# PSUM bank placement of the transposed activations, and the RoPE source in the attention projection

A Trainium2 kernel in raw Bass, reviewed for correctness before it was run.

## The reference

~~~python
import math
import jax, jax.numpy as jnp
from jax import lax
import numpy as np
D_MODEL = 1024
BATCH = 1
SEQ = 256
DEPTH = 2
N_HEADS = 8
HEAD_DIM = D_MODEL // N_HEADS
ROT_DIM = HEAD_DIM // 4
ROPE_THETA = 500000.0
D_FF = ((8 * D_MODEL // 3 + 255) // 256) * 256
MOBA_BLOCK = 256
MOBA_TOPK = 3
MOBA_Q_CHUNK = 64
SB_Q_BLOCK = 128
N_A_LAYERS = DEPTH // 2
N_B_LAYERS = DEPTH - N_A_LAYERS
DEEPNORM_ALPHA = (2.0 * DEPTH) ** 0.25
DEEPNORM_BETA = (8.0 * DEPTH) ** -0.25
LN_EPS = 1e-5
N_SUB = 3
NEG_INF = -1e30
kernel_name = 'yoco_moba_stickbreak_macaron_deepnorm_adaln'
def layer_norm(x, g, b):
    xf = x.astype(jnp.float32)
    mu = jnp.mean(xf, axis=-1, keepdims=True)
    var = jnp.mean(jnp.square(xf - mu), axis=-1, keepdims=True)
    return ((xf - mu) * lax.rsqrt(var + LN_EPS) * g.astype(jnp.float32) + b.astype(jnp.float32)).astype(x.dtype)
def modulate(x, shift, scale):
    return x * (1.0 + scale[:, None, :]) + shift[:, None, :]
def post_norm_residual(x, y, gate, weight, g, b):
    return layer_norm(DEEPNORM_ALPHA * x + weight * (1.0 + gate[:, None, :]) * y, g, b)
def swiglu(h, w_in, w_out):
    g, u = jnp.split(h @ w_in, 2, axis=-1)
    return (jax.nn.silu(g) * u) @ w_out
def split_heads(t):
    b, s, _ = t.shape
    return t.reshape(b, s, N_HEADS, HEAD_DIM).transpose(0, 2, 1, 3)
def merge_heads(t):
    b, h, s, d = t.shape
    return t.transpose(0, 2, 1, 3).reshape(b, s, h * d)
def partial_rotary(t, pos):
    half = ROT_DIM // 2
    inv_freq = jnp.power(ROPE_THETA, -jnp.arange(half, dtype=jnp.float32) * 2.0 / ROT_DIM)
    ang = pos.astype(jnp.float32)[:, None] * inv_freq[None, :]
    cos = jnp.cos(ang)[None, None]
    sin = jnp.sin(ang)[None, None]
    tr = t[..., :ROT_DIM].astype(jnp.float32)
    t1, t2 = tr[..., :half], tr[..., half:]
    rot = jnp.concatenate([t1 * cos - t2 * sin, t2 * cos + t1 * sin], axis=-1).astype(t.dtype)
    return jnp.concatenate([rot, t[..., ROT_DIM:]], axis=-1)
def _moba_one_sequence(q_b, kb_b, vb_b, idx_b, k_own_b, v_own_b, own_mask, scale):
    h, qc, n_sel = idx_b.shape
    heads = jnp.arange(h)[:, None, None]
    kg = kb_b[heads, idx_b]
    vg = vb_b[heads, idx_b]
    s_sel = jnp.einsum('hqd,hqjkd->hqjk', q_b, kg).reshape(h, qc, -1).astype(jnp.float32) * scale
    s_own = jnp.einsum('hqd,hkd->hqk', q_b, k_own_b).astype(jnp.float32) * scale
    s_own = jnp.where(own_mask[None], s_own, NEG_INF)
    p = jax.nn.softmax(jnp.concatenate([s_sel, s_own], axis=-1), axis=-1).astype(vg.dtype)
    n_k = n_sel * MOBA_BLOCK
    p_sel = p[..., :n_k].reshape(h, qc, n_sel, MOBA_BLOCK)
    p_own = p[..., n_k:]
    return (jnp.einsum('hqjk,hqjkd->hqd', p_sel, vg)
            + jnp.einsum('hqk,hkd->hqd', p_own, v_own_b))
def moba_attention(q, k, v):
    b, h, s, dh = q.shape
    scale = dh ** -0.5
    n_full = s // MOBA_BLOCK
    kbar = k[:, :, :n_full * MOBA_BLOCK].reshape(b, h, n_full, MOBA_BLOCK, dh).astype(jnp.float32).mean(axis=3)
    outs = []
    for t0 in range(0, s, MOBA_Q_CHUNK):
        cur = t0 // MOBA_BLOCK
        own_lo = cur * MOBA_BLOCK
        own_hi = min(own_lo + MOBA_BLOCK, s)
        q_c = q[:, :, t0:t0 + MOBA_Q_CHUNK]
        k_own = k[:, :, own_lo:own_hi]
        v_own = v[:, :, own_lo:own_hi]
        own_mask = (own_lo + jnp.arange(own_hi - own_lo))[None, :] <= (t0 + jnp.arange(MOBA_Q_CHUNK))[:, None]
        n_sel = min(MOBA_TOPK, cur)
        if n_sel == 0:
            sc = jnp.einsum('bhqd,bhkd->bhqk', q_c, k_own).astype(jnp.float32) * scale
            p = jax.nn.softmax(jnp.where(own_mask[None, None], sc, NEG_INF), axis=-1).astype(v.dtype)
            outs.append(jnp.einsum('bhqk,bhkd->bhqd', p, v_own))
        else:
            gate = jnp.einsum('bhqd,bhnd->bhqn', q_c.astype(jnp.float32), kbar[:, :, :cur])
            _, idx = lax.top_k(gate, n_sel)
            kb = k[:, :, :cur * MOBA_BLOCK].reshape(b, h, cur, MOBA_BLOCK, dh)
            vb = v[:, :, :cur * MOBA_BLOCK].reshape(b, h, cur, MOBA_BLOCK, dh)
            o = lax.map(lambda a: _moba_one_sequence(a[0], a[1], a[2], a[3], a[4], a[5], own_mask, scale),
                        (q_c, kb, vb, idx, k_own, v_own))
            outs.append(o)
    return jnp.concatenate(outs, axis=2)
def stick_breaking_attention(q, k, v):
    b, h, s, dh = q.shape
    scale = dh ** -0.5
    outs = []
    for t0 in range(0, s, SB_Q_BLOCK):
        t1 = t0 + SB_Q_BLOCK
        z = jnp.einsum('bhqd,bhkd->bhqk', q[:, :, t0:t1], k[:, :, :t1]).astype(jnp.float32) * scale
        strict = jnp.arange(t1)[None, :] < (t0 + jnp.arange(SB_Q_BLOCK))[:, None]
        log_keep = jnp.where(strict, jax.nn.log_sigmoid(-z), 0.0)
        log_after = lax.cumsum(log_keep, axis=3, reverse=True) - log_keep
        w = jnp.where(strict, jnp.exp(jax.nn.log_sigmoid(z) + log_after), 0.0)
        outs.append(jnp.einsum('bhqk,bhkd->bhqd', w.astype(v.dtype), v[:, :, :t1]))
    return jnp.concatenate(outs, axis=2)
def setup_inputs(seed: int = 0) -> dict:
    key = jax.random.key(seed)
    ks = jax.random.split(key, 14)
    d, f = D_MODEL, D_FF
    nrm = jax.random.normal
    return {
        'x': nrm(ks[0], (BATCH, SEQ, d), jnp.float32),
        'c': nrm(ks[1], (BATCH, d), jnp.float32),
        'w_ada': nrm(ks[2], (DEPTH, d, 3 * N_SUB * d), jnp.float32) * (0.1 * d ** -0.5),
        'b_ada': nrm(ks[3], (DEPTH, 3 * N_SUB * d), jnp.float32) * 0.01,
        'ln_g': 1.0 + 0.02 * nrm(ks[4], (DEPTH, N_SUB, d), jnp.float32),
        'ln_b': 0.02 * nrm(ks[5], (DEPTH, N_SUB, d), jnp.float32),
        'w_ffn_in': nrm(ks[6], (DEPTH, 2, d, 2 * f), jnp.float32) * d ** -0.5,
        'w_ffn_out': nrm(ks[7], (DEPTH, 2, f, d), jnp.float32) * (f ** -0.5 * DEEPNORM_BETA),
        'w_qkv_a': nrm(ks[8], (N_A_LAYERS, d, 3 * d), jnp.float32) * d ** -0.5,
        'w_q_b': nrm(ks[9], (N_B_LAYERS, d, d), jnp.float32) * d ** -0.5,
        'w_kv_ada': nrm(ks[10], (d, 2 * d), jnp.float32) * (0.1 * d ** -0.5),
        'b_kv_ada': nrm(ks[11], (2 * d,), jnp.float32) * 0.01,
        'w_kv_b': nrm(ks[12], (d, 2 * d), jnp.float32) * d ** -0.5,
        'w_o': nrm(ks[13], (DEPTH, d, d), jnp.float32) * (d ** -0.5 * DEEPNORM_BETA),
    }
def reference(x, c, w_ada, b_ada, ln_g, ln_b, w_ffn_in, w_ffn_out, w_qkv_a, w_q_b,
              w_kv_ada, b_kv_ada, w_kv_b, w_o):
    b, s, d = x.shape
    pos = jnp.arange(s)
    cond = jax.nn.silu(c)
    k_sh = None
    v_sh = None
    for l in range(DEPTH):
        if l == N_A_LAYERS:
            kv_mod = (cond @ w_kv_ada + b_kv_ada).reshape(b, 2, d)
            kv = modulate(x, kv_mod[:, 0], kv_mod[:, 1]) @ w_kv_b
            k_sh, v_sh = jnp.split(kv, 2, axis=-1)
            k_sh = split_heads(k_sh)
            v_sh = split_heads(v_sh)
        mod = (cond @ w_ada[l] + b_ada[l]).reshape(b, 3 * N_SUB, d)
        h = modulate(x, mod[:, 0], mod[:, 1])
        x = post_norm_residual(x, swiglu(h, w_ffn_in[l, 0], w_ffn_out[l, 0]), mod[:, 2], 0.5, ln_g[l, 0], ln_b[l, 0])
        h = modulate(x, mod[:, 3], mod[:, 4])
        if l < N_A_LAYERS:
            q, k, v = jnp.split(h @ w_qkv_a[l], 3, axis=-1)
            q = partial_rotary(split_heads(q), pos)
            k = partial_rotary(split_heads(k), pos)
            y = moba_attention(q, k, split_heads(v))
        else:
            q = split_heads(h @ w_q_b[l - N_A_LAYERS])
            y = stick_breaking_attention(q, k_sh, v_sh)
        y = merge_heads(y) @ w_o[l]
        x = post_norm_residual(x, y, mod[:, 5], 1.0, ln_g[l, 1], ln_b[l, 1])
        h = modulate(x, mod[:, 6], mod[:, 7])
        x = post_norm_residual(x, swiglu(h, w_ffn_in[l, 1], w_ffn_out[l, 1]), mod[:, 8], 0.5, ln_g[l, 2], ln_b[l, 2])
    return x
_drawn_inputs = setup_inputs
def setup_inputs(seed=0):
    import zlib
    import numpy as np
    out = dict(_drawn_inputs(seed))
    spreads = {}
    factors = {'b_ada': 8.0, 'b_kv_ada': 8.0}
    for name, (base, spread) in spreads.items():
        noise = np.random.default_rng([zlib.crc32(name.encode()), seed]).standard_normal(out[name].shape)
        drawn = base * np.exp(spread * noise) if base else spread * noise
        out[name] = __import__('jax').numpy.asarray(drawn.astype(out[name].dtype))
    for name, factor in factors.items():
        out[name] = (out[name] * factor).astype(out[name].dtype)
    return out
~~~

## The kernel before

This version failed with a data race:

~~~text
PsumBankConflict: PSUM bank conflict (core 0): Activation READ(psum) and the earlier DVE READ(psum) both use PSUM bank 6, partitions 0-31, and nothing orders them: the earlier instruction is DVE instruction #27 and engine Activation is only synchronized with DVE instructions through #25. Two engines may not access one 2048-byte PSUM bank within the same 32-partition quadrant at the same time, reads included and whether or not their bytes overlap (here partitions 0-127 on DVE and 0-127 on Activation): the bank is one single-ported RAM per partition and the hardware does not arbitrate. On trn2 the NEFF runs to completion and NRT reports TRAINIUM_NC_ERROR_TYPE_PSUM_COLLISION (NRT_EXEC_COMPLETED_WITH_ERR, code 1004), a colliding read can return corrupted data and a colliding Activation or DVE write is mostly dropped; measured for every pairing of a PE write, an Activation read or write and a DVE read or write in one block, clean across quadrants and across banks. Order the two with a semaphore wait, or put them on different banks. (neuron-cc's scheduler fences such pairs, in a pass concourse does not run; Tile serializes the accesses to each PSUM bank.)
[cut]
~~~

Parts that the change does not touch are left out, as marked.

~~~python
from contextlib import ExitStack
import numpy as np
import concourse.bass as bass
from concourse import mybir
F32 = mybir.dt.float32
F32R = mybir.dt.float32r
BF16 = mybir.dt.bfloat16
ACT = mybir.ActivationFunctionType
ALU = mybir.AluOpType
AX = mybir.AxisListType
P = 128
D = 1024
SEQ = 256
KT = D // P
TT = SEQ // P
HEADS = 8
DH = D // HEADS
ROT = DH // 4
DFF = 2816
STEPS = DFF // 256
DEPTH = 2
ALPHA = (2.0 * DEPTH) ** 0.25
EPS = 1e-5
SCALE = DH ** -0.5
CH = 2048
RAW = 5
STAGED = 8
SPL = 4
MODS = 9
FFN_CHUNKS = 3 * STEPS
N_FFN = [0] * 4
N_FFN[0] = 0
N_QKV = N_FFN[0] + FFN_CHUNKS
N_WO = [N_QKV + 12, 0]
N_FFN[1] = N_WO[0] + 4
N_KV = N_FFN[1] + FFN_CHUNKS
N_FFN[2] = N_KV + 8
N_Q = N_FFN[2] + FFN_CHUNKS
N_WO[1] = N_Q + 4
N_FFN[3] = N_WO[1] + 4
N_ALL = N_FFN[3] + FFN_CHUNKS
KV = 2
ORDER = [(0, 0), (0, 1), (0, 3), (0, 4), (0, 6), (0, 7), (0, 2), (0, 5),
         (KV, 0), (KV, 1), (1, 0), (1, 1), (0, 8),
         (1, 3), (1, 4), (1, 6), (1, 7), (1, 2), (1, 5), (1, 8)]
UNITS = len(ORDER)
BIAS_AT = [{0: 0, KV: MODS, 1: MODS + 2}[layer] + j for layer, j in ORDER]
def unit(layer, j):
    return ORDER.index((layer, j))
H_OF = [(unit(0, 0), unit(0, 1), None),
# ... lines 51 to 56 left out
GATE_OF = [unit(0, 2), unit(0, 5), unit(0, 8), unit(1, 2), unit(1, 5), unit(1, 8)]
def kept(u):
    return sum(v not in GATE_OF for v in range(u + 1))
FIRST_UNIT = [unit(0, 3), unit(KV, 0), unit(1, 3), None]
START_PRODUCTS = (24, 24)
WAIT_PRODUCTS = 4
GATE_W = [0.5, 1.0, 0.5, 0.5, 1.0, 0.5]
C_ID, C_TRI, C_CAUSAL, C_STRICT, C_KEEP, C_COS, C_SIN = (
    0, 128, 256, 384, 512, 640, 704)
C_ALL = 768
NORM_OF_FFN = [0, 2, 3, 5]
LAST_CHUNK = [N_FFN[0] + FFN_CHUNKS - 1, N_WO[0] + 3, N_FFN[1] + FFN_CHUNKS - 1,
              N_FFN[2] + FFN_CHUNKS - 1, N_WO[1] + 3, N_FFN[3] + FFN_CHUNKS - 1]
H_OF_FFN = [0, 2, 4, 6]
H_AFTER_NORM = [1, 2, 3, 5, 6]
IN_PAIR = [[N_FFN[f] + (3 * s - 1 if s else 0) for s in range(STEPS)] for f in range(4)]
QKV_PAIRS = [N_QKV + 2 * i for i in range(6)]
KV_PAIRS = [N_KV + 2 * i for i in range(4)]
Q_PAIRS = [N_Q + 2 * i for i in range(2)]
PAIRS = IN_PAIR[0] + QKV_PAIRS + IN_PAIR[1] + KV_PAIRS + IN_PAIR[2] + Q_PAIRS + IN_PAIR[3]
PROJECTIONS = QKV_PAIRS + KV_PAIRS + Q_PAIRS
TURNED = QKV_PAIRS[:4] + KV_PAIRS[1:3] + Q_PAIRS
def tile_count(pairs, n, t):
    return 2 * pairs.index(n) + t + 1
def out_chunk(f, s):
    return N_FFN[f] + (3 * s + 4 if s < STEPS - 1 else FFN_CHUNKS - 1)
def build(nc, x, c, w_ada, b_ada, ln_g, ln_b, w_ffn_in, w_ffn_out, w_qkv_a, w_q_b,
          w_kv_ada, b_kv_ada, w_kv_b, w_o, consts, out):
    ctx = ExitStack()
    with ctx:
        def sb(name, shape, dt=F32):
            return ctx.enter_context(nc.sbuf_tensor(name, shape, dt))
        def sem(name):
            return ctx.enter_context(nc.semaphore(name))
# ... lines 91 to 135 left out
        ident_b, causal_b, strict_b = (masks[:, i, :] for i in range(3))
        cos_t = [cst[:, C_COS + ROT * t:C_COS + ROT * (t + 1)] for t in range(TT)]
        sin_t = [cst[:, C_SIN + ROT * t:C_SIN + ROT * (t + 1)] for t in range(TT)]
        silu_t = [tmp[:, 1024:1280], tmp[:, 0:256]]
        a_full = [tmp[:, 1280:1536], tmp[:, 256:512]]
        prob = tmp[:, 0:768].rearrange("p (j t) -> p j t", j=2)
        stick = tmp[:, :].rearrange("p (j t) -> p j t", j=4)
        sp_t = gate[:, 0:768].rearrange("p (j t) -> p j t", j=2)
        q_tok = [h_full[:, 4 * t:4 * t + 4, :].rearrange("p k n -> p (k n)") for t in range(TT)]
        rope_cos = tmp[:, 1024:1152].rearrange("p (g r) -> p g r", g=4)
        rope_sin = tmp[:, 1152:1280].rearrange("p (g r) -> p g r", g=4)
        z = qT[:, :, :].rearrange("p (t h) s -> p t (h s)", t=TT)
        h_fulls = [h_full[:, :, :], tmp[:, 0:1024].rearrange("p (k t) -> p k t", k=KT)]
        psum = ctx.enter_context(nc.psum_tensor("psum", [P, 8, 512], F32))
        gu = [psum[:, 0, :], psum[:, 1, :]]
        misc = [psum[:, 2, :], psum[:, 3, :]]
        misc2 = psum[:, 2:4, :].rearrange("p b n -> p (b n)")
        y = [psum[:, 4 + i, :] for i in range(4)]
        y_tok = [psum[:, 4 + 2 * t:6 + 2 * t, :].rearrange("p b n -> p (b n)") for t in range(TT)]
        tr_bank = [misc, y[0:2]]
        start_bank = [y[2:4], y[0:2]]
        raw_in = [sem(f"raw_in{i}") for i in range(RAW)]
        w_hi_ready = sem("w_hi_ready")
        w_lo_ready = sem("w_lo_ready")
        w_used = sem("w_used")
        ada_in = [sem(f"ada_in{i}") for i in range(2)]
        staged_in = [sem(f"staged_in{i}") for i in range(STAGED + 1)]
        bias_in = sem("bias_in")
        acc_steps = sem("acc_steps")
        unit_out = sem("unit_out")
        mod_ready = sem("mod_ready")
        second_half_kept = sem("second_half_kept")
        masks_ready = sem("masks_ready")
# ... lines 169 to 176 left out
        ln_row_in = sem("ln_row_in")
        turned = sem("turned")
        h_act = sem("h_act")
        h_dve = sem("h_dve")
# ... lines 181 to 202 left out
        out_done = sem("out_done")
        rope_done = sem("rope_done")
        score_ready = sem("score_ready")
        nmax_ready = sem("nmax_ready")
        exp_done = sem("exp_done")
        prob_ready = sem("prob_ready")
        probT_ready = sem("probT_ready")
        probT_kept = sem("probT_kept")
        pv_ready = sem("pv_ready")
        yT_hi_ready = sem("yT_hi_ready")
        yT_lo_ready = sem("yT_lo_ready")
        z_ready = sem("z_ready")
        abs_done = sem("abs_done")
        expn_done = sem("expn_done")
        ln1p_done = sem("ln1p_done")
        keepsum_ready = sem("keepsum_ready")
        stick_ready = sem("stick_ready")
        weight_ready = sem("weight_ready")
        def bank_of(i):
            return start_bank if i in (0, 4) else tr_bank
        block = ctx.enter_context(nc.Block())
        def rows_by_tile(w):
            return w.rearrange("(k p) n -> p k n", p=P)
        def ada_view(w):
            return w.rearrange("(p k) n -> p k n", k=8)
        def inner_chunk(slot, w, start, half):
            to = slot.rearrange("p (k g n) -> p k g n", k=4, g=2)
            rows = rows_by_tile(w)[:, 4 * half:4 * half + 4, :]
            return [(to[:, :, g, :], rows[:, :, start + g * DFF:start + g * DFF + 256]) for g in range(2)]
        def columns_chunk(slot, w, start, half):
            to = slot.rearrange("p (k n) -> p k n", k=4)
            rows = rows_by_tile(w)[:, 4 * half:4 * half + 4, start:start + 512]
            return [(to[:, 2 * i:2 * i + 2, :], rows[:, 2 * i:2 * i + 2, :]) for i in range(2)]
        def rows_chunk(slot, w, start):
            to = slot.rearrange("p (j n) -> p j n", j=2)
            return [(to[:, j:j + 1, :], rows_by_tile(w[start + j * P:start + (j + 1) * P, :])) for j in range(2)]
        def staged(m):
            if m < 3:
                return (qT, kT, v_sb)[m][:, :, :].rearrange("p a n -> p (a n)").rearrange("p (k n) -> p k n", k=2)
            if m < 5:
                return ada[:, m - 3, :, :]
            return raw[:, m - 3, :].rearrange("p (k n) -> p k n", k=2)
        def slot_of(n):
            return raw[:, n % RAW, :]
        @block.sync
        def _(sp):
            def load(n, parts):
# ... lines 250 to 253 left out
                for dst, src in parts:
                    sp.dma_start(dst, src).then_inc(raw_in[n % RAW], 16)
            def load_ffn(f):
                w_in, w_out = w_ffn_in[f // 2, f % 2], w_ffn_out[f // 2, f % 2]
# ... lines 258 to 277 left out
            for m in range(STAGED):
                dst = staged(m)
                src = ada_view(w_ada[0])[:, 2 * (m % 4):2 * (m % 4) + 2, D * (m // 4):D * (m // 4 + 1)]
                if m < STAGED - 1:
                    sp.dma_start(dst, src).then_inc(staged_in[m], 16)
                else:
                    sp.dma_start(dst[:, 0, :], src[:, 0, :]).then_inc(staged_in[m], 16)
                    sp.dma_start(dst[:, 1, :], src[:, 1, :]).then_inc(staged_in[m + 1], 16)
                if m == 3:
                    sp.dma_start(cst[:, 0:P], consts[:, 0:P]).then_inc(cst_in, 16)
            for t in range(TT):
                sp.dma_start(x_sb[:, t, :], x[0, t * P:(t + 1) * P, :]).then_inc(x_in, 16)
            load_ffn(0)
            load_pairs(QKV_PAIRS, w_qkv_a[0], (0, D, 512, D + 512, 2 * D, 2 * D + 512))
# ... lines 292 to 298 left out
            for t in range(TT):
                for half in range(2):
                    sp.wait_ge(x_ready, 2 * 5 + 2 * t + half + 1)
                    cols = slice(half * (D // 2), (half + 1) * (D // 2))
                    sp.dma_start(out[0, t * P:(t + 1) * P, cols], x_sb[:, t, cols]).then_inc(out_done, 16)
            sp.wait_ge(out_done, 64)
        @block.gpsimd
        def _(pool):
            def load_unit(u):
                layer, j = ORDER[u]
                w, b = (w_kv_ada, b_kv_ada) if layer == KV else (w_ada[layer], b_ada[layer])
                if u in GATE_OF:
                    g = GATE_OF.index(u)
                    if g:
                        pool.wait_ge(acc_steps, 8 * GATE_OF[g - 1] + 1)
                    else:
                        pool.wait_ge(set_up, 1)
                    pool.dma_start(bias0[0:1, :], b[j * D:(j + 1) * D].rearrange("(a n) -> a n", a=1))\
                        .then_inc(bias_in, 16)
                for q in range(4):
                    pool.wait_ge(acc_steps, 8 * u + 2 * q - 2)
                    pool.dma_start(ada[:, q % 2, :, :],
                                   ada_view(w)[:, 2 * q:2 * q + 2, j * D:(j + 1) * D])\
                        .then_inc(ada_in[q % 2], 16)
            for u in range(STAGED // 4, UNITS):
                load_unit(u)
        def inner_bank(s, t):
            bank = misc[t] if s < STEPS - 1 else gu[t]
            return bank[:, 0:256].rearrange("p (j n) -> p j n", j=2)
        def modulated(i, t, half):
            return 4 * i + 2 * (1 - t if i == 4 else t) + half + 1
        def step_count(f, s, t):
            return 2 * STEPS * f + 2 * s + t + 1
        def wait_tile(engine, n, t):
            if t == 0:
                engine.wait_ge(first_tile, PAIRS.index(n) + 1)
            else:
                engine.wait_ge(w_used, n + 2)
        @block.scalar
        def _(act):
            def split_hi(n):
                act.wait_ge(raw_in[n % RAW], 32 * (n // RAW + 1))
                if n >= SPL:
                    act.wait_ge(w_used, n - SPL + 1)
                nc.scalar.activation(w_hi[:, n % SPL, :], raw[:, n % RAW, :], ACT.Copy).then_inc(w_hi_ready, 1)
            def silu(f, s, t):
                wait_tile(act, IN_PAIR[f][s], t)
                nc.scalar.activation(silu_t[t], gu[t][:, 0:256], ACT.Silu).then_inc(silu_ready, 1)
            def inner_hi(f, s, t):
                act.wait_ge(a_turned, step_count(f, s, t))
                nc.scalar.activation(a_hi[:, s % 2, :, t * P:(t + 1) * P], inner_bank(s, t), ACT.Copy)\
                  .then_inc(a_hi_ready, 1)
            def ffn(f):
# ... lines 352 to 382 left out
                nc.scalar.preload_act_table(ACT.Sqrt)
            def keep_unit(u, tiles=KT):
                act.wait_ge(unit_out, u + 1)
                for k in range(tiles):
                    src = misc[k // 4][:, (k % 4) * P:(k % 4 + 1) * P]
                    last = nc.scalar.activation(src, src, ACT.Copy,
                                                accum_out=modT[:, bass.ds(u, 1), k:k + 1].rearrange("p a k -> p (a k)"))
                last.then_inc(mod_ready, 1)
            def load_ln_rows(i):
                if i:
                    act.wait_ge(x_ready, 2 * i)
                act.dma_start(g_row[:, :], ln_g[i // 3, i % 3, :].partition_broadcast(P)).then_inc(ln_row_in, 16)
                act.dma_start(b_row[:, :], ln_b[i // 3, i % 3, :].partition_broadcast(P)).then_inc(ln_row_in, 16)
            def keep_gate(i):
                act.wait_ge(unit_out, GATE_OF[i] + 1)
                nc.scalar.activation(gate[:, :], misc2, ACT.Copy, scale=-GATE_W[i], bias=GATE_W[i])\
                  .then_inc(gate_ready, 1)
            def h_pair(i, t, half):
                act.wait_ge(turned, modulated(i, t, half))
                act.wait_ge(coef_ready, i + 1)
                for k in (4 * half, 4 * half + 1):
                    last = nc.scalar.activation(h_fulls[t][:, k, :], bank_of(i)[t][half][:, (k % 4) * P:(k % 4 + 1) * P],
                                                ACT.Identity, scale=coef[:, i, 0, k:k + 1], bias=coef[:, i, 1, k:k + 1])
                last.then_inc(h_act, 1)
            def h_hi(i, t, half):
                act.wait_ge(h_act, modulated(i, t, half))
                act.wait_ge(h_dve, modulated(i, t, half))
                nc.scalar.activation(hT_hi[:, 4 * half:4 * half + 4, t * P:(t + 1) * P],
                                     h_fulls[t][:, 4 * half:4 * half + 4, :], ACT.Copy).then_inc(h_hi_ready, 1)
            def deviation(i, t):
                act.wait_ge(mean_ready, 2 * i + t + 1)
                nc.scalar.activation(y_tok[t], z[:, t, :], ACT.Square, bias=nmean[:, t:t + 1],
                                     accum_out=sq[:, t:t + 1]).then_inc(sq_ready, 1)
                act.wait_ge(sq_ready, 2 * i + t + 1)
                nc.scalar.activation(sd[:, t:t + 1], sq[:, t:t + 1], ACT.Sqrt, scale=1.0 / D, bias=eps_t[:, 0:1])\
                  .then_inc(sd_ready, 1)
            def norm(i, table=None):
                h = H_AFTER_NORM[i]
                for t in range(TT):
                    deviation(i, t)
                    if t == 1 and table is not None:
                        nc.scalar.preload_act_table(table)
                    for half in range(2):
                        h_pair(h, t, half)
                        h_hi(h, t, half)
            def keep_yT(layer, h):
                act.wait_ge(pv_ready, HEADS * layer + h + 1)
                nc.scalar.activation(hT_hi[:, h, :], gu[h % 2][:, 0:SEQ], ACT.Copy).then_inc(yT_hi_ready, 1)
            def keep_values(n, t, group):
                wait_tile(act, n, t)
                nc.scalar.activation(v_sb[:, t, 512 * group:512 * group + 512], gu[t], ACT.Copy).then_inc(tile_kept, 1)
            def keep_tile(n, t, rotary=False):
                wait_tile(act, n, t)
                first = ROT if rotary else 0
                nc.scalar.activation(q_tok[t].rearrange("p (g d) -> p g d", g=4)[:, :, first:],
                                     gu[t].rearrange("p (g d) -> p g d", g=4)[:, :, first:], ACT.Copy)\
                  .then_inc(tile_kept, 1)
            def keep_heads(n, t, side, group, scale=1.0):
                act.wait_ge(tile_turned, tile_count(TURNED, n, t))
                nc.scalar.activation(side[:, 4 * group:4 * group + 4, t * P:(t + 1) * P],
                                     misc[t].rearrange("p (g t) -> p g t", g=4), ACT.Copy, scale=scale)\
                  .then_inc(head_kept, 1)
            nc.scalar.preload_act_table(ACT.Silu)
            for r, w in enumerate((ln_g, ln_b)):
                act.dma_start(tmp[0:48, r * P:(r + 1) * P], w.rearrange("l s (k p) -> (l s k) p", p=P))\
                   .then_inc(rows_in, 16)
            for block_, row, b, first, rows in ((0, 0, b_ada[0], 0, 72), (0, 72, b_kv_ada, 0, 8),
                                                (1, 0, b_kv_ada, 8, 8), (1, 8, b_ada[1], 0, 72)):
                act.dma_start(tmp[row:row + rows, (2 + block_) * P:(3 + block_) * P],
                              b.rearrange("(k p) -> k p", p=P)[first:first + rows, :]).then_inc(rows_in, 16)
            act.wait_ge(c_in, 16)
            nc.scalar.activation(cond[:, :], cond[:, :], ACT.Silu).then_inc(cond_ready, 1)
            act.wait_ge(rows_turned, 1)
            nc.scalar.activation(rowsT[:, :], misc[1][:, 0:256], ACT.Copy).then_inc(rows_ready, 1)
            keep_unit(0, KT // 2)
            keep_unit(1, KT // 2)
            for t in range(TT):
                for half in range(2):
# ... lines 461 to 465 left out
            n = N_QKV
            q0, k0, q1, k1, v0, v1 = QKV_PAIRS
            def soft_exp(h):
                act.wait_ge(nmax_ready, h + 1)
                if h >= 2:
                    act.wait_ge(probT_ready, h - 1)
                nc.scalar.activation(prob[:, h % 2, 0:P], y[h % 2][:, 0:P], ACT.Exp, scale=SCALE,
                                     bias=nmx[:, h, 0:1], accum_out=rs[:, h, 0:1])
                nc.scalar.activation(prob[:, h % 2, P:384], y[h % 2][:, P:384], ACT.Exp, scale=SCALE,
                                     bias=nmx[:, h, 1:2], accum_out=rs[:, h, 1:2]).then_inc(exp_done, 1)
            def keep_probT(h):
                act.wait_ge(probT_ready, h + 1)
                nc.scalar.activation(qT[:, h, :], y[2 + h % 2][:, 0:SEQ], ACT.Copy)
                nc.scalar.activation(kT[:, h, 0:P], y[2 + h % 2][:, SEQ:384], ACT.Copy).then_inc(probT_kept, 1)
            split_hi(n + 2)
            keep_tile(q0, 0, rotary=True)
            split_hi(n + 3)
            nc.scalar.preload_act_table(ACT.Exp)
            keep_tile(q0, 1, rotary=True)
            act.wait_ge(x_scaled_done, 1)
            keep_heads(q0, 0, qT, 0)
            split_hi(n + 4)
            keep_tile(k0, 0, rotary=True)
            keep_heads(q0, 1, qT, 0)
            split_hi(n + 5)
            keep_tile(k0, 1, rotary=True)
            keep_heads(k0, 0, kT, 0)
            split_hi(n + 6)
            split_hi(n + 7)
            keep_tile(q1, 0, rotary=True)
            keep_heads(k0, 1, kT, 0)
            keep_tile(q1, 1, rotary=True)
            act.wait_ge(x_scaled_done, 2)
            keep_heads(q1, 0, qT, 1)
            split_hi(n + 8)
            soft_exp(0)
            split_hi(n + 9)
            keep_tile(k1, 0, rotary=True)
            keep_heads(q1, 1, qT, 1)
            keep_probT(0)
            soft_exp(1)
            keep_tile(k1, 1, rotary=True)
            keep_heads(k1, 0, kT, 1)
            keep_probT(1)
            load_ln_rows(1)
            split_hi(n + 10)
            soft_exp(2)
            split_hi(n + 11)
            keep_values(v0, 0, 0)
            keep_heads(k1, 1, kT, 1)
            keep_probT(2)
            soft_exp(3)
            keep_values(v0, 1, 0)
            keep_probT(3)
# ... lines 520 to 630 left out
        def _(dve):
# ... lines 632 to 640 left out
            def accumulate(u, q):
# ... lines 642 to 652 left out
                for r in range(2):
# ... lines 654 to 656 left out
                    if q == 0 and r == 0:
                        if u not in GATE_OF:
                            nc.vector.tensor_scalar(sums, src[:, r, :], factor, None, ALU.mult).then_inc(acc_steps, 1)
                            continue
                        dve.wait_ge(bias_in, 16 * GATE_OF.index(u) + 16)
                        base = bias0[:, :]
                    else:
# ... lines 664 to 684 left out
            def inner(f, s, t):
                dve.wait_ge(silu_ready, step_count(f, s, t))
                nc.vector.tensor_tensor(a_full[t], gu[t][:, 256:512], silu_t[t], ALU.mult).then_inc(a_ready, 1)
            def inner_lo(f, s, t):
                dve.wait_ge(a_hi_ready, step_count(f, s, t))
# ... lines 690 to 729 left out
                            split_lo(n + 3 * s + 3)
                            split_lo(n + 3 * s + 4)
                        continue
                    inner(f, s, 1)
                    for q in quarters[1]:
                        accumulate(u, q)
                    inner_lo(f, s, 0)
                    split_lo(n + 3 * s + 3)
            def h_pair(i, t, half):
                dve.wait_ge(turned, modulated(i, t, half))
                dve.wait_ge(coef_ready, i + 1)
                for k in (4 * half + 2, 4 * half + 3):
                    last = nc.vector.tensor_scalar(h_fulls[t][:, k, :], bank_of(i)[t][half][:, (k % 4) * P:(k % 4 + 1) * P],
                                                   coef[:, i, 0, k:k + 1], coef[:, i, 1, k:k + 1], ALU.mult, ALU.add)
                last.then_inc(h_dve, 1)
            def h_lo(i, t, half):
                dve.wait_ge(h_hi_ready, 4 * i + 2 * t + half + 1)
                at = hT_hi[:, 4 * half:4 * half + 4, t * P:(t + 1) * P]
                nc.vector.tensor_tensor(hT_lo[:, 4 * half:4 * half + 4, t * P:(t + 1) * P],
                                        h_fulls[t][:, 4 * half:4 * half + 4, :], at.bitcast(F32),
                                        ALU.subtract).then_inc(h_lo_ready, 1)
            def residual(i, t, half):
                if (t, half) == (1, 1):
                    dve.wait_ge(w_used, LAST_CHUNK[i] + 1)
                else:
                    dve.wait_ge(y_ready, 3 * i + 2 * t + half + 1)
                cols = slice(half * (D // 2), (half + 1) * (D // 2))
                own(nc.vector.tensor_tensor(z[:, t, cols], y_tok[t][:, cols], gate[:, cols], ALU.mult))
                own(nc.vector.scalar_tensor_tensor(out=z[:, t, cols], in0=x_sb[:, t, cols], scalar=ALPHA,
                                                   in1=z[:, t, cols], op0=ALU.mult, op1=ALU.add,
                                                   accum_out=total[:, 2 * t + half:2 * t + half + 1]))
# ... lines 761 to 770 left out
            def x_scaled(i, t):
                dve.wait_ge(ln_row_in, 32 * (i + 1))
                dve.wait_ge(xn_ready, 4 * i + 2 * t + 2)
                nc.vector.tensor_tensor(x_sb[:, t, :], z[:, t, :], g_row[:, :], ALU.mult).then_inc(x_scaled_done, 1)
            def x_shifted(i, t):
                dve.wait_ge(x_scaled_done, 2 * i + t + 1)
                nc.vector.tensor_tensor(x_sb[:, t, :], x_sb[:, t, :], b_row[:, :], ALU.add).then_inc(x_ready, 1)
            def norm(i):
                h = H_AFTER_NORM[i]
# ... lines 780 to 846 left out
                for half in range(2):
                    h_pair(0, t, half)
                if t == 1:
                    split_lo(0)
                for half in range(2):
                    h_lo(0, t, half)
            split_lo(1)
            ffn(0, (1,))
            norm(0)
            n = N_QKV
            q0, k0, q1, k1, v0, v1 = QKV_PAIRS
            def rope(pair, t):
                wait_tile(dve, pair, t)
                x_rot = gu[t].rearrange("p (g d) -> p g d", g=4)[:, :, 0:ROT]
                to = q_tok[t].rearrange("p (g d) -> p g d", g=4)
                half = ROT // 2
                wide = [P, 4, ROT]
                nc.vector.tensor_tensor(rope_cos, x_rot, cos_t[t].unsqueeze(1).to_broadcast(wide), ALU.mult)
                own(nc.vector.tensor_tensor(rope_sin, x_rot, sin_t[t].unsqueeze(1).to_broadcast(wide), ALU.mult))
                nc.vector.tensor_tensor(to[:, :, 0:half], rope_cos[:, :, 0:half], rope_sin[:, :, half:ROT], ALU.subtract)
                nc.vector.tensor_tensor(to[:, :, half:ROT], rope_cos[:, :, half:ROT], rope_sin[:, :, 0:half], ALU.add)\
                  .then_inc(rope_done, 1)
            def soft_max(h):
                dve.wait_ge(score_ready, h + 1)
                nc.vector.reduce_max(mx[:, h, 0:1], y[h % 2][:, 0:P], AX.X)
                own(nc.vector.reduce_max(mx[:, h, 1:2], y[h % 2][:, P:384], AX.X))
                nc.vector.tensor_scalar(nmx[:, h, :], mx[:, h, :], -SCALE, None, ALU.mult).then_inc(nmax_ready, 1)
            def soft_scale(h):
# ... lines 875 to 880 left out
            dve.wait_ge(cst_in, 32)
            for m, mask in enumerate((ident, causal, strict)):
                last = nc.vector.tensor_copy(masks[:, m, :], mask)
            last.then_inc(masks_ready, 1)
# ... lines 885 to 1003 left out
            last_norm(5)
        @block.tensor
        def _(pe):
            def three(dst, stat, mov, start, stop):
                (s_hi, s_lo), (m_hi, m_lo) = stat, mov
                nc.tensor.matmul(dst, s_hi, m_hi, start=start, stop=False)
                nc.tensor.matmul(dst, s_hi, m_lo, start=False, stop=False)
                return nc.tensor.matmul(dst, s_lo, m_hi, start=False, stop=stop)
            def w_half(n, k):
                m, at = n + k // 4, (k % 4) * 512
                return w_hi[:, m % SPL, at:at + 512], w_lo[:, m % SPL, at:at + 512]
            def w_rows(n, j, half):
                at = j * 1024 + half * 512
                return w_hi[:, n % SPL, at:at + 512], w_lo[:, n % SPL, at:at + 512]
            def h_tok(k, t):
                return hT_hi[:, k, t * P:(t + 1) * P], hT_lo[:, k, t * P:(t + 1) * P]
            def turn_half(i, t, half, src, banks):
                for k in range(4 * half, 4 * half + 4):
                    last = nc.tensor.transpose(banks[t][half][:, (k % 4) * P:(k % 4 + 1) * P],
                                               src[:, t, k * P:(k + 1) * P], ident)
                last.then_inc(turned, 1)
            def turn_normed(i, t):
                for half in range(2):
                    pe.wait_ge(xn_ready, 4 * i + 2 * t + half + 1)
                    turn_half(H_AFTER_NORM[i], t, half, z, tr_bank)
            def turn_x(i, t):
                for half in range(2):
                    turn_half(i, t, half, x_sb, start_bank)
            def turn_unit(u, sums=acc):
                pe.wait_ge(acc_steps, 8 * u + 8)
                for k in range(KT):
                    last = nc.tensor.transpose(misc[k // 4][:, (k % 4) * P:(k % 4 + 1) * P],
                                               sums[:, k * P:(k + 1) * P], ident)
                last.then_inc(unit_out, 1)
            def spread_gate(i):
                pe.wait_ge(acc_steps, 8 * GATE_OF[i] + 8)
                for half in range(2):
                    last = nc.tensor.matmul(misc[half], neg_ones[:, :], acc[:, half * 512:(half + 1) * 512],
                                            start=True, stop=True)
                last.then_inc(unit_out, 1)
            def stay_busy(times):
                for _ in range(times):
                    nc.tensor.matmul(gu[0], zeros[:, 0:P], zeros[:, :], start=True, stop=True)
            def wide(n, t, h=None, between=(None, None)):
                at_k, other = between
                for k in range(KT):
                    if k == at_k:
                        other()
# ... lines 1052 to 1058 left out
                if t == 0:
                    last.then_inc(first_tile, 1)
            def add_rows(n, operand, t, halves=(0, 1), first=False, last=False):
                for half in halves:
                    for j in range(2):
# ... lines 1064 to 1069 left out
            def last_pair(n, operands, ready, i, between=None):
# ... lines 1071 to 1084 left out
                if i < 5:
                    turn_normed(i, 0)
                add_rows(n + 1, operands[1], 1, (1,), last=True).then_inc(w_used, 1)
            def lead(n, i):
                stay_busy(WAIT_PRODUCTS)
# ... lines 1090 to 1099 left out
            def ffn(f, norm_before=None):
# ... lines 1101 to 1105 left out
                if f == 2:
                    pe.wait_ge(tile_kept, tile_count(PROJECTIONS, KV_PAIRS[3], 1))
                wide(pairs[0], 1, h)
                turn_inner(f, 0, 0)
                for s in range(1, STEPS):
# ... lines 1111 to 1123 left out
                    pe.wait_ge(w_lo_ready, o + 1)
                    add_rows(o, inner(s - 1), 0, first=s == 1)
                    inner_done(f, s - 1, 1)
                    add_rows(o, inner(s - 1), 1, first=s == 1).then_inc(w_used, 1)
                    if first_unit is not None and s % 2 == 0 and s < STEPS - 2:
                        inner_done(f, s, 0)
                        turn_unit(first_unit + s // 2 - 1)
                i = NORM_OF_FFN[f]
                inner_done(f, STEPS - 2, 1)
                spread_gate(i)
                last_pair(out_chunk(f, STEPS - 2), (inner(STEPS - 2), inner(STEPS - 1)),
                          lambda c, t: inner_done(f, STEPS - 2 + c, t), i,
                          between=lambda: turn_inner(f, STEPS - 1, 1))
            def turn_tile(n, t):
                count = tile_count(TURNED, n, t)
                if n in QKV_PAIRS:
                    pe.wait_ge(rope_done, count)
                pe.wait_ge(tile_kept, tile_count(PROJECTIONS, n, t))
                if count > 2:
                    pe.wait_ge(head_kept, count - 2)
                for g in range(4):
                    last = nc.tensor.transpose(misc[t][:, g * P:(g + 1) * P], q_tok[t][:, g * P:(g + 1) * P], ident)
                last.then_inc(tile_turned, 1)
            def project(n, t, between=(None, None)):
                before = PROJECTIONS.index(n) - 1
                pe.wait_ge(tile_kept, 2 * before + t + 1)
                if PROJECTIONS[before] in QKV_PAIRS[:4]:
                    pe.wait_ge(rope_done, tile_count(TURNED, PROJECTIONS[before], t))
                wide(n, t, between=between)
            def weigh_values(layer, h, first, second):
                if layer == 0:
                    pe.wait_ge(probT_kept, h + 1)
                if h >= 2:
                    pe.wait_ge(yT_lo_ready, HEADS * layer + h - 1)
                nc.tensor.matmul(gu[h % 2][:, 0:SEQ], v_sb[:, 0, h * DH:(h + 1) * DH], first, start=True, stop=False)
                nc.tensor.matmul(gu[h % 2][:, P:SEQ], v_sb[:, 1, h * DH:(h + 1) * DH], second, start=False, stop=True)\
                  .then_inc(pv_ready, 1)
            def heads_pair(j):
                return lambda jj, t: h_tok(2 * j + jj, t)
            def output_rows(layer, j):
                pe.wait_ge(yT_lo_ready, HEADS * layer + 2 * j + 2)
                pe.wait_ge(w_lo_ready, N_WO[layer] + j + 1)
                add_rows(N_WO[layer] + j, heads_pair(j), 0, first=j == 0)
                add_rows(N_WO[layer] + j, heads_pair(j), 1, first=j == 0).then_inc(w_used, 1)
            def output_end(layer):
                last_pair(N_WO[layer] + 2, (heads_pair(2), heads_pair(3)),
# ... lines 1170 to 1193 left out
            def scores(h):
# ... lines 1195 to 1200 left out
                nc.tensor.matmul(s[:, P:384], qT[:, h, P:SEQ], kT[:, h, :], start=True, stop=False)
                nc.tensor.matmul(s[:, SEQ:384], ident_b, causal_b, start=False, stop=True).then_inc(score_ready, 1)
            def turn_probs(h):
                pe.wait_ge(prob_ready, h + 1)
# ... lines 1205 to 1247 left out
            turn_probs(7)
            pe.wait_ge(tile_kept, tile_count(PROJECTIONS, v1, 1))
            for h in range(4):
                weigh_values(0, h, qT[:, h, :], kT[:, h, 0:P])
# ... lines 1252 to 1273 left out
            project(v1, 1)
            pe.wait_ge(tile_kept, tile_count(PROJECTIONS, v1, 0))
            pe.wait_ge(head_kept, 12)
            ffn(2)
# ... lines 1278 to 1281 left out
            def stick_scores(h):
# ... lines 1283 to 1285 left out
                nc.tensor.matmul(s[:, SEQ:384], kT[:, h, P:SEQ], qT[:, h, P:SEQ], start=False, stop=True,
                                 skip_group_check=True).then_inc(z_ready, 1)
            def stick_log_weights(h):
                pe.wait_ge(keepsum_ready, h + 1)
# ... lines 1290 to 1295 left out
            for h in range(HEADS + 3):
# ... lines 1297 to 1307 left out
                if h == 3:
                    pe.wait_ge(tile_kept, tile_count(PROJECTIONS, q1, 1))
                if h >= 3:
                    pe.wait_ge(weight_ready, h - 2)
# ... lines 1312 to 1316 left out
_INS = ["x", "c", "w_ada", "b_ada", "ln_g", "ln_b", "w_ffn_in", "w_ffn_out", "w_qkv_a", "w_q_b",
# ... lines 1318 to 1334 left out
def kernel(**inputs):
# ... lines 1336 to 1340 left out
    for name in _INS:
        a = np.ascontiguousarray(inputs[name])
        arrays["in_" + name] = a
        args.append(nc.dram_tensor("in_" + name, a.shape, mybir.dt.from_np(a.dtype), kind="ExternalInput").ap())
    arrays["in_consts"] = shape_constants()
    args.append(nc.dram_tensor("in_consts", (P, C_ALL), F32, kind="ExternalInput").ap())
    args.append(nc.dram_tensor("out", (1, SEQ, D), F32, kind="ExternalOutput").ap())
# ... lines 1348 to 1351 left out
~~~

## The change

The change keeps ScalarE and VectorE out of each other's PSUM banks. `turn_place` puts the 128-column tiles that ScalarE modulates and those that VectorE modulates into separate banks, for the initial and layer-switch transposes as well as those after each norm. In the QKV projection ScalarE now copies the whole tile out of PSUM, and VectorE applies RoPE in place on that SBUF copy. The waits that served only the shared PSUM read are simplified.

~~~diff
--- before.py
+++ after.py
@@ -151,10 +151,8 @@
         misc = [psum[:, 2, :], psum[:, 3, :]]
         misc2 = psum[:, 2:4, :].rearrange("p b n -> p (b n)")
         y = [psum[:, 4 + i, :] for i in range(4)]
         y_tok = [psum[:, 4 + 2 * t:6 + 2 * t, :].rearrange("p b n -> p (b n)") for t in range(TT)]
-        tr_bank = [misc, y[0:2]]
-        start_bank = [y[2:4], y[0:2]]
         raw_in = [sem(f"raw_in{i}") for i in range(RAW)]
         w_hi_ready = sem("w_hi_ready")
         w_lo_ready = sem("w_lo_ready")
         w_used = sem("w_used")
@@ -217,10 +215,8 @@
         ln1p_done = sem("ln1p_done")
         keepsum_ready = sem("keepsum_ready")
         stick_ready = sem("stick_ready")
         weight_ready = sem("weight_ready")
-        def bank_of(i):
-            return start_bank if i in (0, 4) else tr_bank
         block = ctx.enter_context(nc.Block())
         def rows_by_tile(w):
             return w.rearrange("(k p) n -> p k n", p=P)
         def ada_view(w):
@@ -326,8 +322,15 @@
             bank = misc[t] if s < STEPS - 1 else gu[t]
             return bank[:, 0:256].rearrange("p (j n) -> p j n", j=2)
         def modulated(i, t, half):
             return 4 * i + 2 * (1 - t if i == 4 else t) + half + 1
+        def turn_place(i, t, k):
+            pair = k // 2
+            if i in (0, 4):
+                bank, at = y[2 * (1 - t) + pair % 2], (k % 2 + 2 * (pair // 2)) * P
+            else:
+                bank, at = ((misc + y[0:2]) if t == 0 else (y[2:4] + misc))[pair], (k % 2) * P
+            return bank[:, at:at + P]
         def step_count(f, s, t):
             return 2 * STEPS * f + 2 * s + t + 1
         def wait_tile(engine, n, t):
             if t == 0:
@@ -400,9 +403,9 @@
             def h_pair(i, t, half):
                 act.wait_ge(turned, modulated(i, t, half))
                 act.wait_ge(coef_ready, i + 1)
                 for k in (4 * half, 4 * half + 1):
-                    last = nc.scalar.activation(h_fulls[t][:, k, :], bank_of(i)[t][half][:, (k % 4) * P:(k % 4 + 1) * P],
+                    last = nc.scalar.activation(h_fulls[t][:, k, :], turn_place(i, t, k),
                                                 ACT.Identity, scale=coef[:, i, 0, k:k + 1], bias=coef[:, i, 1, k:k + 1])
                 last.then_inc(h_act, 1)
             def h_hi(i, t, half):
                 act.wait_ge(h_act, modulated(i, t, half))
@@ -430,14 +433,11 @@
                 nc.scalar.activation(hT_hi[:, h, :], gu[h % 2][:, 0:SEQ], ACT.Copy).then_inc(yT_hi_ready, 1)
             def keep_values(n, t, group):
                 wait_tile(act, n, t)
                 nc.scalar.activation(v_sb[:, t, 512 * group:512 * group + 512], gu[t], ACT.Copy).then_inc(tile_kept, 1)
-            def keep_tile(n, t, rotary=False):
+            def keep_tile(n, t):
                 wait_tile(act, n, t)
-                first = ROT if rotary else 0
-                nc.scalar.activation(q_tok[t].rearrange("p (g d) -> p g d", g=4)[:, :, first:],
-                                     gu[t].rearrange("p (g d) -> p g d", g=4)[:, :, first:], ACT.Copy)\
-                  .then_inc(tile_kept, 1)
+                nc.scalar.activation(q_tok[t], gu[t], ACT.Copy).then_inc(tile_kept, 1)
             def keep_heads(n, t, side, group, scale=1.0):
                 act.wait_ge(tile_turned, tile_count(TURNED, n, t))
                 nc.scalar.activation(side[:, 4 * group:4 * group + 4, t * P:(t + 1) * P],
                                      misc[t].rearrange("p (g t) -> p g t", g=4), ACT.Copy, scale=scale)\
@@ -477,35 +477,35 @@
                 act.wait_ge(probT_ready, h + 1)
                 nc.scalar.activation(qT[:, h, :], y[2 + h % 2][:, 0:SEQ], ACT.Copy)
                 nc.scalar.activation(kT[:, h, 0:P], y[2 + h % 2][:, SEQ:384], ACT.Copy).then_inc(probT_kept, 1)
             split_hi(n + 2)
-            keep_tile(q0, 0, rotary=True)
+            keep_tile(q0, 0)
             split_hi(n + 3)
             nc.scalar.preload_act_table(ACT.Exp)
-            keep_tile(q0, 1, rotary=True)
+            keep_tile(q0, 1)
             act.wait_ge(x_scaled_done, 1)
             keep_heads(q0, 0, qT, 0)
             split_hi(n + 4)
-            keep_tile(k0, 0, rotary=True)
+            keep_tile(k0, 0)
             keep_heads(q0, 1, qT, 0)
             split_hi(n + 5)
-            keep_tile(k0, 1, rotary=True)
+            keep_tile(k0, 1)
             keep_heads(k0, 0, kT, 0)
             split_hi(n + 6)
             split_hi(n + 7)
-            keep_tile(q1, 0, rotary=True)
+            keep_tile(q1, 0)
             keep_heads(k0, 1, kT, 0)
-            keep_tile(q1, 1, rotary=True)
+            keep_tile(q1, 1)
             act.wait_ge(x_scaled_done, 2)
             keep_heads(q1, 0, qT, 1)
             split_hi(n + 8)
             soft_exp(0)
             split_hi(n + 9)
-            keep_tile(k1, 0, rotary=True)
+            keep_tile(k1, 0)
             keep_heads(q1, 1, qT, 1)
             keep_probT(0)
             soft_exp(1)
-            keep_tile(k1, 1, rotary=True)
+            keep_tile(k1, 1)
             keep_heads(k1, 0, kT, 1)
             keep_probT(1)
             load_ln_rows(1)
             split_hi(n + 10)
@@ -738,9 +738,9 @@
             def h_pair(i, t, half):
                 dve.wait_ge(turned, modulated(i, t, half))
                 dve.wait_ge(coef_ready, i + 1)
                 for k in (4 * half + 2, 4 * half + 3):
-                    last = nc.vector.tensor_scalar(h_fulls[t][:, k, :], bank_of(i)[t][half][:, (k % 4) * P:(k % 4 + 1) * P],
+                    last = nc.vector.tensor_scalar(h_fulls[t][:, k, :], turn_place(i, t, k),
                                                    coef[:, i, 0, k:k + 1], coef[:, i, 1, k:k + 1], ALU.mult, ALU.add)
                 last.then_inc(h_dve, 1)
             def h_lo(i, t, half):
                 dve.wait_ge(h_hi_ready, 4 * i + 2 * t + half + 1)
@@ -855,11 +855,11 @@
             norm(0)
             n = N_QKV
             q0, k0, q1, k1, v0, v1 = QKV_PAIRS
             def rope(pair, t):
-                wait_tile(dve, pair, t)
-                x_rot = gu[t].rearrange("p (g d) -> p g d", g=4)[:, :, 0:ROT]
+                dve.wait_ge(tile_kept, tile_count(PROJECTIONS, pair, t))
                 to = q_tok[t].rearrange("p (g d) -> p g d", g=4)
+                x_rot = to[:, :, 0:ROT]
                 half = ROT // 2
                 wide = [P, 4, ROT]
                 nc.vector.tensor_tensor(rope_cos, x_rot, cos_t[t].unsqueeze(1).to_broadcast(wide), ALU.mult)
                 own(nc.vector.tensor_tensor(rope_sin, x_rot, sin_t[t].unsqueeze(1).to_broadcast(wide), ALU.mult))
@@ -1016,20 +1016,18 @@
                 at = j * 1024 + half * 512
                 return w_hi[:, n % SPL, at:at + 512], w_lo[:, n % SPL, at:at + 512]
             def h_tok(k, t):
                 return hT_hi[:, k, t * P:(t + 1) * P], hT_lo[:, k, t * P:(t + 1) * P]
-            def turn_half(i, t, half, src, banks):
-                for k in range(4 * half, 4 * half + 4):
-                    last = nc.tensor.transpose(banks[t][half][:, (k % 4) * P:(k % 4 + 1) * P],
-                                               src[:, t, k * P:(k + 1) * P], ident)
-                last.then_inc(turned, 1)
             def turn_normed(i, t):
                 for half in range(2):
                     pe.wait_ge(xn_ready, 4 * i + 2 * t + half + 1)
-                    turn_half(H_AFTER_NORM[i], t, half, z, tr_bank)
+                    for k in range(4 * half, 4 * half + 4):
+                        last = nc.tensor.transpose(turn_place(H_AFTER_NORM[i], t, k), z[:, t, k * P:(k + 1) * P], ident)
+                    last.then_inc(turned, 1)
             def turn_x(i, t):
-                for half in range(2):
-                    turn_half(i, t, half, x_sb, start_bank)
+                for k in range(KT):
+                    last = nc.tensor.transpose(turn_place(i, t, k), x_sb[:, t, k * P:(k + 1) * P], ident)
+                last.then_inc(turned, 2)
             def turn_unit(u, sums=acc):
                 pe.wait_ge(acc_steps, 8 * u + 8)
                 for k in range(KT):
                     last = nc.tensor.transpose(misc[k // 4][:, (k % 4) * P:(k % 4 + 1) * P],
@@ -1137,19 +1135,17 @@
             def turn_tile(n, t):
                 count = tile_count(TURNED, n, t)
                 if n in QKV_PAIRS:
                     pe.wait_ge(rope_done, count)
-                pe.wait_ge(tile_kept, tile_count(PROJECTIONS, n, t))
+                else:
+                    pe.wait_ge(tile_kept, tile_count(PROJECTIONS, n, t))
                 if count > 2:
                     pe.wait_ge(head_kept, count - 2)
                 for g in range(4):
                     last = nc.tensor.transpose(misc[t][:, g * P:(g + 1) * P], q_tok[t][:, g * P:(g + 1) * P], ident)
                 last.then_inc(tile_turned, 1)
             def project(n, t, between=(None, None)):
-                before = PROJECTIONS.index(n) - 1
-                pe.wait_ge(tile_kept, 2 * before + t + 1)
-                if PROJECTIONS[before] in QKV_PAIRS[:4]:
-                    pe.wait_ge(rope_done, tile_count(TURNED, PROJECTIONS[before], t))
+                pe.wait_ge(tile_kept, 2 * PROJECTIONS.index(n) - 2 + t + 1)
                 wide(n, t, between=between)
             def weigh_values(layer, h, first, second):
                 if layer == 0:
                     pe.wait_ge(probT_kept, h + 1)
~~~

## The check

The check is the build for the chip, then a run in the instruction-level simulator with its race detector on. The run must end, and the outputs must be finite and agree with the reference within bounds. The ways it can end:

A. it passes
B. a data race: two accesses to the same memory (SBUF, PSUM or DRAM) that nothing orders, a PSUM bank conflict among them
C. a semaphore race: a wait that different increments can meet, or an increment or clear that is not ordered with a wait and can change what the wait sees
D. deadlock or hang: instructions wait on each other for ever, whether the build finds the cycle, the simulator stops, or the run times out
E. NaN or inf turns up in an output or on the way
F. wrong values: finite, but they differ from the reference by more than the check allows
G. a read of memory that was never written or still holds another tile's data, or an access out of bounds
H. the build refuses the kernel: no space, an operand or instruction that the hardware rules do not allow, or a check of the builder such as low-precision accumulation
I. the chip stops the program with an error

## The review, before the run

**Reported conflict.** In `h_pair`, ScalarE takes k = 4·half and 4·half+1 (pairs 0, 2), and VectorE takes the next two (pairs 1, 3).
- For i in (0, 4), `y[2 * (1 - t) + pair % 2]` gives ScalarE bank 6 and VectorE bank 7 at t=0, then banks 4 and 5 at t=1.
- Columns are `(k % 2 + 2 * (pair // 2)) * P`, so pairs 0 and 2 fill 0–511 without overlap.
- `turn_x` signals only after all eight transposes, so PE is not writing a bank while it is read.

**Transposes after a norm.** At t=0 the pairs use banks 2, 3, 4, 5; at t=1 they use 6, 7, 2, 3. Within each half the two readers differ. While half 0 is read, PE writes half 1 into the other two banks.

**Reuse of `misc` by t=1, half 1.**
- PE needs `xn_ready` 4i+4, which depends on ScalarE's `sd_ready` 2i+2 from `deviation(i, 1)`.
- In ScalarE program order that follows `h_hi(h, 0, 1)`, which waits on `h_act` and `h_dve`. Both readers of t=0 have finished.

**Reuse of y banks.**
- `deviation` writes Square scratch over `y_tok[t]`. Half 1 of t=0 goes into y[0:2] after `xn_ready`, hence after that scratch write and after the residual reads.
- The still-open sum in `last_pair` is y[3], bank 7, which the t=0 transposes do not touch.
- t=1, half 0 enters y[2:4] after `deviation(i, 1)`.
- `turn_x(4, 1)` then `turn_x(4, 0)` keep their old banks. By the t=1 KV product, all h3 reads should be complete.

**Later writers of `misc`.** `turn_inner(f, 0, 0)` follows `wide(pairs[0], 1, h)`, which needs the low halves of t=1. `turn_tile(q0, 0)` waits for `rope_done`, which now follows `keep_tile`; both engines' norm code comes earlier in program order.

**Counts of `turned`.** H0 brings it to 4 by two increments of 2. H1–H3 reach 16. H4 adds 2 for t=1 (17, 18) and 2 for t=0 (19, 20), which matches `modulated`. An increment of 2 on a PE instruction is unusual next to the increments of 1 seen elsewhere; a builder refusal is a small risk.

**RoPE.**
- `keep_tile` copies 512 columns, and `rope` waits `tile_kept` for the same tile; both count q0, k0, q1, k1 in order.
- Both products read `x_rot` before the in-place writes, and `own(...)` separates them.
- `turn_tile` gets ScalarE's completion transitively through `rope_done`.
- Overwriting `q_tok[t]` is safe: `keep_heads(q0, 0)` waits `tile_turned` before `keep_tile(k0, 0)`, and each later tile has the same pattern.
- `gu` now has ScalarE as its only reader here, so `project` needs only `tile_kept`; 2·index−2+t+1 equals the old value.

**Least trusted place.** `rope` now depends on ScalarE's program order. `keep_tile(k0, 0)` follows the wait for `x_scaled_done` 1. `keep_tile(k1, 0)` follows `soft_exp(0)`, and `keep_tile(k1, 1)` follows `keep_probT(0)` and `soft_exp(1)`. VectorE must therefore run `x_scaled(0, 0)` before `rope(k0, 0)`, `x_scaled(0, 1)` and `soft_max(0)` before `rope(k1, 0)`, and `soft_scale(0)` and `soft_max(1)` before `rope(k1, 1)`. That VectorE sequence is not shown. The opposite order would now deadlock, though readiness order favours the safe one.

**Other shared banks.**
- `silu` then `inner`, and `soft_max` then `soft_exp`, are ordered by semaphores; `inner_lo` follows `inner_hi` through `a_hi_ready`.
- The stick-breaking reads of z are mostly hidden. A concurrent ScalarE and VectorE read could remain there; the PSUM page of the Trainium skill counts even two reads as a collision.

**Layout and numerics.** Writer and readers share `turn_place`, so tile k reaches slot k. RoPE reads the same fp32 values after a plain copy. List concatenation and slice shapes are valid, and no visible code still uses the removed helpers.

Chances: A 70%, B 12%, C 2%, D 8%, E 1%, F 2%, G 1%, H 3%, I 1%.

Forecast: A

## The result

The version failed with a data race.

~~~text
RaceCondition: Single-core race (core 0)
WRITE(tmp) without proper synchronization with prior op READ(tmp) which is DVE instruction #195, but this WRITE is only synchronized with DVE instructions through #194.
Prior Instruction I-2631 : DVE TensorTensor wait:S[dve_step]>=15 out=[dt.float32@h_full_set:[[1024, 128], [128, 4], [1, 16]]] in=[dt.float32@tmp_set+1024:[[1536, 128], [32, 4], [1, 16]], dt.float32@tmp_set+1168:[[1536, 128], [32, 4], [1, 16]]] op=AluOpType.subtract 
Current Instruction I-2639 : DVE TensorTensor wait:S[tile_kept]>=2 out=[dt.float32@tmp_set+1024:[[1536, 128], [1, 128]]] in=[dt.float32@h_full_set+512:[[1024, 128], [128, 4], [1, 32]], dt.float32@cst_set+672:[[768, 128], [0, 4], [1, 32]]] op=AluOpType.mult 
~~~

## The repair

A later version passed the same check. Against the failing version:

~~~diff
--- before.py
+++ after.py
@@ -136,20 +136,20 @@
         ident_b, causal_b, strict_b = (masks[:, i, :] for i in range(3))
         cos_t = [cst[:, C_COS + ROT * t:C_COS + ROT * (t + 1)] for t in range(TT)]
         sin_t = [cst[:, C_SIN + ROT * t:C_SIN + ROT * (t + 1)] for t in range(TT)]
         silu_t = [tmp[:, 1024:1280], tmp[:, 0:256]]
         a_full = [tmp[:, 1280:1536], tmp[:, 256:512]]
         prob = tmp[:, 0:768].rearrange("p (j t) -> p j t", j=2)
         stick = tmp[:, :].rearrange("p (j t) -> p j t", j=4)
         sp_t = gate[:, 0:768].rearrange("p (j t) -> p j t", j=2)
         q_tok = [h_full[:, 4 * t:4 * t + 4, :].rearrange("p k n -> p (k n)") for t in range(TT)]
-        rope_cos = tmp[:, 1024:1152].rearrange("p (g r) -> p g r", g=4)
-        rope_sin = tmp[:, 1152:1280].rearrange("p (g r) -> p g r", g=4)
+        rope_cos = [tmp[:, 1024 + 256 * t:1152 + 256 * t].rearrange("p (g r) -> p g r", g=4) for t in range(TT)]
+        rope_sin = [tmp[:, 1152 + 256 * t:1280 + 256 * t].rearrange("p (g r) -> p g r", g=4) for t in range(TT)]
         z = qT[:, :, :].rearrange("p (t h) s -> p t (h s)", t=TT)
         h_fulls = [h_full[:, :, :], tmp[:, 0:1024].rearrange("p (k t) -> p k t", k=KT)]
         psum = ctx.enter_context(nc.psum_tensor("psum", [P, 8, 512], F32))
         gu = [psum[:, 0, :], psum[:, 1, :]]
         misc = [psum[:, 2, :], psum[:, 3, :]]
         misc2 = psum[:, 2:4, :].rearrange("p b n -> p (b n)")
         y = [psum[:, 4 + i, :] for i in range(4)]
         y_tok = [psum[:, 4 + 2 * t:6 + 2 * t, :].rearrange("p b n -> p (b n)") for t in range(TT)]
         raw_in = [sem(f"raw_in{i}") for i in range(RAW)]
@@ -855,22 +855,25 @@
             norm(0)
             n = N_QKV
             q0, k0, q1, k1, v0, v1 = QKV_PAIRS
             def rope(pair, t):
                 dve.wait_ge(tile_kept, tile_count(PROJECTIONS, pair, t))
                 to = q_tok[t].rearrange("p (g d) -> p g d", g=4)
                 x_rot = to[:, :, 0:ROT]
                 half = ROT // 2
                 wide = [P, 4, ROT]
-                nc.vector.tensor_tensor(rope_cos, x_rot, cos_t[t].unsqueeze(1).to_broadcast(wide), ALU.mult)
-                own(nc.vector.tensor_tensor(rope_sin, x_rot, sin_t[t].unsqueeze(1).to_broadcast(wide), ALU.mult))
-                nc.vector.tensor_tensor(to[:, :, 0:half], rope_cos[:, :, 0:half], rope_sin[:, :, half:ROT], ALU.subtract)
-                nc.vector.tensor_tensor(to[:, :, half:ROT], rope_cos[:, :, half:ROT], rope_sin[:, :, 0:half], ALU.add)\
+                count = tile_count(TURNED, pair, t)
+                if count > 2:
+                    dve.wait_ge(rope_done, count - 2)
+                nc.vector.tensor_tensor(rope_cos[t], x_rot, cos_t[t].unsqueeze(1).to_broadcast(wide), ALU.mult)
+                own(nc.vector.tensor_tensor(rope_sin[t], x_rot, sin_t[t].unsqueeze(1).to_broadcast(wide), ALU.mult))
+                nc.vector.tensor_tensor(to[:, :, 0:half], rope_cos[t][:, :, 0:half], rope_sin[t][:, :, half:ROT], ALU.subtract)
+                nc.vector.tensor_tensor(to[:, :, half:ROT], rope_cos[t][:, :, half:ROT], rope_sin[t][:, :, 0:half], ALU.add)\
                   .then_inc(rope_done, 1)
             def soft_max(h):
                 dve.wait_ge(score_ready, h + 1)
                 nc.vector.reduce_max(mx[:, h, 0:1], y[h % 2][:, 0:P], AX.X)
                 own(nc.vector.reduce_max(mx[:, h, 1:2], y[h % 2][:, P:384], AX.X))
                 nc.vector.tensor_scalar(nmx[:, h, :], mx[:, h, :], -SCALE, None, ALU.mult).then_inc(nmax_ready, 1)
             def soft_scale(h):
                 dve.wait_ge(exp_done, h + 1)
                 own(nc.vector.reciprocal(rinv[:, h, :], rs[:, h, :]))
~~~

## Which parts matter

Each of these was run through the same check:

- only the part of the repair at lines 864 to 867 (from `nc.vector.tensor_tensor(rope_cos, x_rot, cos_t[t].unsqueeze(1).to_broa`) of the failing version: was refused by the build ("AssertionError: tensor_tensor partition size mismatch: AP[0] has 4 partitions, AP[1] has 128 partitions /   line 1347, in kernel: build(nc, *args) /   line 630, in build: @block.vector")

## Why

**The fault.** `rope` has one scratch pair for both tiles:

`rope_cos = tmp[:, 1024:1152].rearrange("p (g r) -> p g r", g=4)`
`rope_sin = tmp[:, 1152:1280].rearrange("p (g r) -> p g r", g=4)`

Each call writes both halves with the two products, then reads them with a subtract and an add. In the reported pair of calls, nothing orders the first call's reads before the second call's first write.

**Placing the two instructions.**
- The prior one is a subtract that reads `tmp_set+1024` and `tmp_set+1168` and writes `h_full_set` with no offset. 1168 is 1152 + ROT/2, the second half of each `rope_sin` group. The output is `q_tok[0]`.
- The current one multiplies `h_full_set+512`, which is `q_tok[1]`, by `cst_set+672`. `cos_t[1]` starts at 640 + 32 = 672. Its wait is `tile_kept` >= 2, and `tile_count(PROJECTIONS, q0, 1)` = 0 + 1 + 1 = 2.

So this is `rope(q0, 1)` overwriting `rope_cos` against the subtract of `rope(q0, 0)`: a write after a read on one engine.

**Why nothing orders them.**
- Within the trip, `own(...)` stands on the `rope_sin` product. The subtract shows the resulting wait, `dve_step` >= 15. That covers DVE through #194; the subtract is #195.
- The only wait at the head of the next call is `tile_kept` >= 2. ScalarE reaches that increment by `keep_tile(q0, 0)`, `split_hi(n + 3)`, `preload_act_table` and `keep_tile(q0, 1)`.
- In the printed ScalarE order, the first wait seen to depend on a `rope` is in `keep_heads(q0, 0, qT, 0)`, which comes after both. So `tile_kept` = 2 says nothing about `rope(q0, 0)`.

**Was it new?** The scratch lines are untouched by the change. The old `wait_tile(dve, pair, t)` waited on `w_used`, the same PE increment that ScalarE's `keep_tile(q0, 1)` waits for. The new wait therefore carries at least as much order, and the old version very probably had the same race. It stopped earlier, at a conflict naming DVE #27, so this is not run.

**What the repair does.**
- The lists indexed by t move the t=1 scratch to `tmp[:, 1280:1408]` and `tmp[:, 1408:1536]`. The reported write and read no longer share bytes. This cures the reported pair.
- The added `dve.wait_ge(rope_done, count - 2)` cannot be what removes this report. For `rope(q0, 1)` the count is 2, so `if count > 2` skips it.
- That wait guards the next use of the same scratch: `rope(k0, 0)` has count 3 and waits for `rope_done` 1. In the printed ScalarE order this looks implied already. `keep_tile(k0, 0)` follows `keep_heads(q0, 0)`, which needs `tile_turned` from `turn_tile(q0, 0)`, which needs `rope_done` 1. The later pairs follow the same pattern. The split without the wait is not run.

**The partial run.** Only the part at lines 864 to 867 was tried, without the lists. The build refused it: `rope_cos[t]` on a single access pattern takes an index out of the partition dimension, leaving 4 partitions against 128. This shows that the indexed uses need the list definitions. It says nothing about the race.

**Not settled.** A smaller repair that the arithmetic supports is the two lists with their indexed uses, without the added wait (not run). The wait alone on shared scratch would leave the reported pair unordered, since its count is 2 (not run).

## On a chip

Harm on a chip is not shown. The Trainium skill's page "VectorE: DVE Perf Modes" measures stale data for a read after a write on the Vector engine with no semaphore, and says one intervening DVE operation removes it. This fault is a write after a read with `rope`'s add between the two, a case the page does not measure.

## The review in hindsight

The review looked at the right function and stopped one step short. It wrote "Both products read `x_rot` before the in-place writes, and `own(...)` separates them." That covers order inside one call. It then checked reuse across calls for `q_tok[t]` and `gu`, which have one buffer per t. The scratch behind `rope_cos` and `rope_sin` was never listed as a buffer, so the order between consecutive calls on one engine went unchecked.

The code showed otherwise:
- `rope_cos` and `rope_sin` carry no t index, while `silu_t` and `a_full` beside them are lists by t.
- The `own(...)` inside `rope` shows that this kernel marks same-engine dependences explicitly, and none covers the last two reads.
- `tile_kept` 2 comes from `keep_tile(q0, 1)`, before ScalarE has waited on anything that `rope` produces.

The review's "Least trusted place" traced ScalarE's order in detail for a deadlock. The same trace, asked what `tile_kept` 2 proves about `rope(q0, 0)`, gives the answer "nothing". The place it named for a possible remaining collision was the hidden stick-breaking reads instead.

The bank analysis of `turn_place` and the doubled `turned` increment hold up: the repair leaves both alone and the later version passed.

## What to carry to other kernels

When a helper is called once per tile, list every scratch buffer it writes and check the next call's writes against the last call's reads and writes, even when both run on one engine. A wait on another engine's counter does not order them unless the increment it waits for itself comes after a wait, direct or through a chain of engines, on the completion of the earlier call's accesses. When a version stopped at an early error, treat the code past that point as unchecked, including lines the change does not touch.
